# A change to a kernel

A Trainium2 kernel in Tile for eight cores. Each change is traced through the code before it is run; then its result is given, and at the end why.

## The inputs

From the reference program:

~~~python
D_MODEL = 1024
BATCH = 1
SEQ = 1024
DEPTH = 1
D_MIX = D_MODEL
D_FOX = D_MIX // 2
D_RET = D_MIX - D_FOX
FOX_HEADS = 8
FOX_HEAD_DIM = D_FOX // FOX_HEADS
RET_HEADS = 4
RET_HEAD_DIM = D_RET // RET_HEADS
D_FF = 2816
BLOCK_Q = 128
RET_CHUNK = 128
ROPE_BASE = 10000.0
LN_EPS = 1e-5
N_MOD = 9
DEEPNORM_ALPHA = (2.0 * DEPTH) ** 0.25
DEEPNORM_BETA = (8.0 * DEPTH) ** -0.25
FFN_RES_WEIGHT = 0.5
SPLITS = [D_FOX, 2 * D_FOX, 3 * D_FOX, 3 * D_FOX + FOX_HEADS,
          3 * D_FOX + FOX_HEADS + D_RET, 3 * D_FOX + FOX_HEADS + 2 * D_RET,
          3 * D_FOX + FOX_HEADS + 3 * D_RET]
D_IN_PROJ = 3 * D_FOX + FOX_HEADS + 4 * D_RET
kernel_name = "fox_retnet_hymba_macaron_deepnorm_adaln"
_first_inputs = setup_float32
_narrow_inputs = setup_float32
~~~

The reference program's inputs, by name, type and shape, before any split over the cores:

~~~text
x: bfloat16 [1, 1024, 1024]
c: bfloat16 [1, 1024]
w_ada: bfloat16 [1, 1024, 9216]
b_ada: bfloat16 [1, 9216]
ffn1_w_gate: bfloat16 [1, 1024, 2816]
ffn1_w_up: bfloat16 [1, 1024, 2816]
ffn1_w_down: bfloat16 [1, 2816, 1024]
ln1_g: bfloat16 [1, 1024]
ln1_b: bfloat16 [1, 1024]
w_in: bfloat16 [1, 1024, 3592]
fox_b_f: bfloat16 [1, 8]
ret_gn_g: bfloat16 [1, 512]
ret_gn_b: bfloat16 [1, 512]
w_o: bfloat16 [1, 1024, 1024]
ln2_g: bfloat16 [1, 1024]
ln2_b: bfloat16 [1, 1024]
ffn2_w_gate: bfloat16 [1, 1024, 2816]
ffn2_w_up: bfloat16 [1, 1024, 2816]
ffn2_w_down: bfloat16 [1, 2816, 1024]
ln3_g: bfloat16 [1, 1024]
ln3_b: bfloat16 [1, 1024]
~~~

## The kernel

This version passes the check below.

~~~python
from contextlib import ExitStack
import numpy as np
import ml_dtypes
from concourse import bass, mybir
from concourse.libnrt import (
    PhysicalAddress,
    get_dma_mask_from_physical,
    logical_to_physical_core_id,
)
BF = mybir.dt.bfloat16
F32 = mybir.dt.float32
ALU = mybir.AluOpType
ACTF = mybir.ActivationFunctionType
AX = mybir.AxisListType
POOL = mybir.EngineType.Pool
D = 1024
P = 128
KT = 8
FF = 1408
MT = 11
HD = 64
EPS = 1e-5
ALPHA = 2.0 ** 0.25
NEG = -1e30
FCH = [(0, 256), (256, 384), (640, 384), (1024, 384)]
PE, ACT, DVE, SP = (
    mybir.EngineType.PE,
    mybir.EngineType.Activation,
    mybir.EngineType.DVE,
    mybir.EngineType.SP,
)
PKW = 652
TABW = 288
def input_shard_spec():
    ax = ("core_a", "core_b", "hbm")
    return {
        "c": (None, ax),
        "w_ada": (None, ax, None),
        "ffn1_w_gate": (None, None, "hbm"),
        "ffn1_w_up": (None, None, "hbm"),
        "ffn1_w_down": (None, "hbm", None),
        "ffn2_w_gate": (None, None, "hbm"),
        "ffn2_w_up": (None, None, "hbm"),
        "ffn2_w_down": (None, "hbm", None),
        "ret_gn_g": (None, "hbm"),
        "ret_gn_b": (None, "hbm"),
    }
def const_table():
    i = np.arange(P)
    ident = np.eye(P)
    trineg = np.where(i[None, :] <= i[:, None], 0.0, NEG)
    tri = (i[:, None] <= i[None, :]).astype(np.float64)
    sel = (i[:, None] % 32 == np.arange(4)[None, :]).astype(np.float64)
    t = np.concatenate([ident, tri, trineg, sel], axis=1)
    return t.astype(ml_dtypes.bfloat16)
def core_table():
    out = np.zeros((8, P, TABW), np.float32)
    inv = (10000.0 ** (-np.arange(64, dtype=np.float32) / 64)).astype(np.float32)
    for r in range(8):
        g, h = r // 2, r % 2
        t = out[r]
        for b, ch in enumerate((g, 7 - g)):
            pos = (ch * P + np.arange(P)).astype(np.float32)
            ang = (pos[:, None] * inv[None, :]).astype(np.float32).astype(np.float64)
            t[:, b * 128 : b * 128 + 64] = np.cos(ang)
            t[:, b * 128 + 64 : b * 128 + 128] = np.sin(ang)
            i = ch * P + np.arange(P, dtype=np.float64) - 512.0
            for hh in range(2):
                gam = 1.0 - 2.0 ** (-5.0 - (2 * h + hh))
                t[:, 256 + 2 * b + hh] = gam ** (-i) * 128 ** -0.5
                t[:, 260 + 2 * b + hh] = gam**i
                t[:, 264 + 2 * b + hh] = 0.5 * gam ** (2 * i)
            n, o = ((3, 0), (7, 3))[b]
            for c in range(n):
                t[:, 268 + o + c] = 1.0 if c < ch else 0.0
                t[:, 278 + o + c] = 0.0 if c < ch else NEG
    return out
def phys_of_rank(arm, rank):
    base = arm.logical - arm.logical % 8
    return logical_to_physical_core_id(base + rank, arm.node_id_4, trn_type="TRN2")
def take(mask, taken, n):
    free = [e for e in range(16) if (mask >> e) & 1 and not (taken >> e) & 1]
    assert len(free) >= n, (mask, taken, n)
    return sum(1 << e for e in free[:n])
def fan_out(cc, me, dests, per):
    pinned = {}
    taken = 0
    order = sorted(dests, key=lambda d: bin(get_dma_mask_from_physical(me, d[0])).count("1"))
    for d in order:
        m = take(get_dma_mask_from_physical(me, d[0]), taken, per)
        taken |= m
        pinned[d[0]] = m
    return pinned
def pair_send(tc, cc, out, in_, sem):
    for arm in tc.SwitchCoreId([POOL], n=128):
        me = arm.pa.phys
        p = PhysicalAddress.from_phys(me ^ 1)
        mask = get_dma_mask_from_physical(me, me ^ 1) & 0xFFFF
        cc.remote_dma_fused(
            [
                bass.RemoteDMATransfer(
                    dma_engine_mask=mask,
                    src=in_,
                    dst=bass.Dst(out, rid=p.rid, pnc=p.pnc, write_sem=sem.sem),
                )
            ]
        )
def group_send(tc, cc, in_, sem, ranks_of, slot_of, per):
    for arm in tc.SwitchCoreId([POOL], n=256):
        me = arm.pa.phys
        rank = arm.logical % 8
        out = slot_of(rank)
        dests = [(phys_of_rank(arm, r), out, in_) for r in ranks_of(rank)]
        masks = fan_out(cc, me, dests, per)
        tr = []
        for ph, o, i_ in dests:
            pa = PhysicalAddress.from_phys(ph)
            tr.append(
                bass.RemoteDMATransfer(
                    dma_engine_mask=masks[ph],
                    src=i_,
                    dst=bass.Dst(o, rid=pa.rid, pnc=pa.pnc, write_sem=sem.sem),
                )
            )
        cc.remote_dma_fused(tr)
def kernel(tc, ins, outs):
    nc = tc.nc
    out = outs[0]
    pid = nc.partition_id()
    g = pid // 2
    hp = pid % 2
    cst_d = nc.inline_tensor(const_table(), name="cst_tab")
    tab_d = nc.inline_tensor(core_table(), name="core_tab")
    def after(later, earlier):
        tc.add_manual_dep(
            later.ins,
            earlier.ins.name,
            mybir.DependencyInfo(mybir.DependencyClass.Sync, mybir.DependencyReason.DATA),
            reason="paced load",
        )
    with ExitStack() as es:
        sb = es.enter_context(tc.sbuf_pool(name="sb", bufs=1))
        wp = es.enter_context(tc.sbuf_pool(name="wp", bufs=1))
        rp = es.enter_context(tc.sbuf_pool(name="rp", bufs=1))
        wk = es.enter_context(tc.sbuf_pool(name="wk", bufs=1))
        ps = es.enter_context(tc.psum_pool(name="ps", bufs=1))
        def mm(dt=F32, shape=None):
            return ps.tile(shape or [P, 512], dt, name="mmt", tag="mm", bufs=4)
        rm = [rp.tile([P, 8, n], F32, name=f"rm{n}") for n in (16, 24, 32)]
        rpr = [[rp.tile([P, D], BF, name=f"rpr{s}{b}") for b in range(2)] for s in range(2)]
        rpr.append(rpr[0])
        rpk = [rp.tile([P, 4, PKW], BF, name=f"rpk{b}") for b in range(2)]
        rst = [rp.tile([P, 4, 256], BF, name=f"rst{b}") for b in range(2)]
        finall = rp.tile([P, 8, D], BF, name="finall")
        adab = finall[:].rearrange("p a b -> p (a b)")
        shared = [t[:] for t in rm] + [t[:] for r in rpr[:2] for t in r] + [t[:] for t in rpk + rst] + [finall[:]]
        cc = es.enter_context(
            tc.collective(replica_groups=[list(range(8))], shared_outs=shared, sems=24)
        )
        sems = list(cc.sems)
        es.enter_context(tc.manual_schedule(engines={PE, ACT, DVE, SP, POOL}))
        def sem():
            return sems.pop(0)
        paced = []
        def wload(out_, in_, lag=2, first=None):
            i = nc.sync.dma_start(out=out_, in_=in_)
            if first is not None:
                after(i, first)
            elif len(paced) >= lag:
                after(i, paced[-lag])
            paced.append(i)
            return i
        cin = sb.tile([P, 1], BF, name="cin")
        nc.sync.dma_start(out=cin[:], in_=ins["c"][0, :].unsqueeze(1))
        ada = sb.tile([P, 2048], BF, name="ada", tag="ff")
        nc.sync.dma_start(out=ada[:], in_=ins["w_ada"][0, :, 0:2048])
        cst = sb.tile([P, 388], BF, name="cst")
        nc.scalar.dma_start(out=cst[:], in_=cst_d[:, :])
        ident = cst[:, 0:128]
        tri = cst[:, 128:256]
        trineg = cst[:, 256:384]
        vrow = sb.tile([104, P], BF, name="vrow")
        nc.scalar.dma_start(out=vrow[0:72, :], in_=ins["b_ada"][0, :].rearrange("(a b) -> a b", b=P))
        xr = [sb.tile([P, D], BF, name=f"xr{b}", tag=f"xa{b}") for b in range(2)]
        row = [g * 128, (7 - g) * 128]
        for b in range(2):
            nc.sync.dma_start(out=xr[b][:], in_=ins["x"][0, bass.ds(row[b], 128), :])
        cact = sb.tile([P, 1], BF, name="cact")
        nc.scalar.activation(cact[:], cin[:], ACTF.Silu)
        for j, n in enumerate(("ln1_g", "ln1_b", "ln2_g", "ln2_b")):
            nc.scalar.dma_start(
                out=vrow[72 + 8 * j : 80 + 8 * j, :], in_=ins[n][0, :].rearrange("(a b) -> a b", b=P)
            )
        tab = sb.tile([P, TABW], F32, name="tab")
        nc.scalar.dma_start(out=tab[:], in_=tab_d[bass.ds(pid, 1), :, :].squeeze(0))
        def gu_tile(i):
            return wp.tile([P, 2, KT, FCH[i][1]], BF, name=f"gu{i}", tag=f"gu{i}")
        def load_gu(tag, t, i, first=None, parts=(0, 1)):
            c0, cs = FCH[i]
            for j in parts:
                n = ("gate", "up")[j]
                src = ins[f"{tag}_w_{n}"][0, :, c0 : c0 + cs].rearrange("(k p) c -> p k c", p=P)
                wload(t[:, j, :, :], src, first=first if j == parts[0] else None)
        def lk(gu, j, k, m):
            c = m * P
            for (c0, cs), w in zip(FCH, gu):
                if c0 <= c < c0 + cs:
                    return w[:, j, k, c - c0 : c - c0 + P]
        def load_dn(tag):
            dw = []
            for n in range(2):
                d = wp.tile([P, MT, 512], BF, name=f"dw{n}", tag=f"dw{n}")
                src = ins[f"{tag}_w_down"][0, :, n * 512 : n * 512 + 512].rearrange("(m p) c -> p m c", p=P)
                for m0, m1 in ((0, 6), (6, 11)):
                    wload(d[:, m0:m1, :], src[:, m0:m1, :])
                dw.append(d)
            return dw
        brow = {}
        def load_brow(q):
            for n in ("g", "b"):
                t = sb.tile([P, D], BF, name=f"br{q}{n}", tag=f"br{q % 2}{n}")
                wload(t[:], ins[f"ln{q}_{n}"][0, :].partition_broadcast(P))
                brow[q, n] = t
        gu1 = [gu_tile(i) for i in range(4)]
        load_gu("ffn1", gu1[0], 0, parts=(0,))
        mod = sb.tile([P, 72], F32, name="mod")
        vcol = sb.tile([P, 104], F32, name="vcol")
        c0s = (0, 16, 40, 72)
        def ada_mm(q, src):
            n = c0s[q + 1] - c0s[q]
            p = mm()
            for j in range(n):
                nc.tensor.matmul(p[:, j : j + 1], src[:, j * P : (j + 1) * P], cact[:], start=True, stop=True)
            t = sb.tile([P, n], F32, name=f"adap{q}")
            cp = nc.vector.tensor_copy(t[:], p[:, 0:n])
            s = sem()
            group_send(tc, cc, t[:], s, lambda r: list(range(8)), lambda r: rm[q][:, r, :], 2)
            cc.wait_inc(s, 16, acquire=[rm[q][:]])
            return cp
        def ada_sum(q):
            c0, c1 = c0s[q], c0s[q + 1]
            nc.vector.tensor_reduce(mod[:, c0:c1], rm[q][:].rearrange("p r f -> p f r"), axis=AX.X, op=ALU.add)
            nc.vector.tensor_tensor(mod[:, c0:c1], mod[:, c0:c1], vcol[:, c0:c1], ALU.add)
        gb = {}
        AB = {}
        modb = sb.tile([P, 72], BF, name="modb")
        def gate_rows(q, c0, scale):
            t = sb.tile([P, D], BF, name=f"gb{q}")
            nc.vector.tensor_copy(modb[:, c0 : c0 + 8], mod[:, c0 : c0 + 8])
            for n in range(2):
                p = mm()
                for k in range(4):
                    col = c0 + n * 4 + k
                    nc.tensor.matmul(
                        p[:, k * P : (k + 1) * P],
                        modb[:, col : col + 1].to_broadcast([P, P]),
                        ident,
                        start=True,
                        stop=True,
                    )
                nc.scalar.mul(t[:, n * 512 : (n + 1) * 512], p[:], scale)
            gb[q] = t
        def ln_cols(q, sh, sc, lg):
            a = sb.tile([P, 8], F32, name=f"lnA{q}")
            b = sb.tile([P, 8], F32, name=f"lnB{q}")
            s_ = sb.tile([P, 8], F32, name=f"lnS{q}")
            nc.vector.tensor_scalar(s_[:], mod[:, sc : sc + 8], 1.0, None, ALU.add)
            nc.vector.tensor_tensor(a[:], s_[:], vcol[:, lg : lg + 8], ALU.mult)
            nc.vector.tensor_tensor(b[:], s_[:], vcol[:, lg + 8 : lg + 16], ALU.mult)
            nc.vector.tensor_tensor(b[:], b[:], mod[:, sh : sh + 8], ALU.add)
            AB[q] = (a, b)
        cp0 = ada_mm(0, ada)
        load_gu("ffn1", gu1[0], 0, first=cp0, parts=(1,))
        for i in range(1, 4):
            load_gu("ffn1", gu1[i], i)
        wload(adab[:, 0:3072], ins["w_ada"][0, :, 2048:5120])
        W1 = load_dn("ffn1")
        for c0 in (3072, 5120):
            wload(adab[:, c0 : c0 + 2048], ins["w_ada"][0, :, c0 + 2048 : c0 + 4096])
        load_brow(1)
        xT = sb.tile([P, KT, 256], BF, name="xT", tag="hx")
        for b in range(2):
            p = mm(BF, [P, KT, P])
            for k in range(KT):
                nc.tensor.transpose(p[:, k, :], xr[b][:, k * P : (k + 1) * P], ident)
            (nc.vector.tensor_copy if b == 0 else nc.scalar.copy)(xT[:, :, b * P : (b + 1) * P], p[:])
        vp = mm(BF, [P, 1024])
        nc.tensor.transpose(vp[:, 0:104], vrow[:], ident[0:104, 0:104])
        nc.scalar.copy(vcol[:], vp[:, 0:104])
        ada_sum(0)
        sc1 = sb.tile([P, 8], F32, name="sc1")
        nc.vector.tensor_scalar(sc1[:], mod[:, 8:16], 1.0, None, ALU.add)
        hT1 = sb.tile([P, KT, 256], BF, name="hT1", tag="hh")
        for k in range(KT):
            if k % 4 != 3:
                nc.vector.tensor_scalar(
                    hT1[:, k, :], xT[:, k, :], sc1[:, k : k + 1], mod[:, k : k + 1], ALU.mult, ALU.add
                )
            else:
                nc.scalar.activation(
                    hT1[:, k, :], xT[:, k, :], ACTF.Identity, bias=mod[:, k : k + 1], scale=sc1[:, k : k + 1]
                )
        diag = sb.tile([P, 10, P], BF, name="diag")
        m01 = sb.tile([P, 10], BF, name="m01")
        nc.gpsimd.memset(adab[:, 7168:8192], 0.0)
        nc.gpsimd.tensor_copy(m01[:], tab[:, 268:278])
        for c in range(10):
            nc.gpsimd.tensor_scalar(diag[:, c, :], ident, tab[:, 268 + c : 269 + c], None, ALU.mult)
        lfx = []
        for b in range(2):
            t = sb.tile([P, 2, 4, 32], BF, name=f"lfx{b}")
            nc.gpsimd.memset(t[:], 0.0)
            lfx.append(t)
            nc.gpsimd.tensor_scalar(xr[b][:], xr[b][:], ALPHA, None, ALU.mult)
        ff1 = sb.tile([P, MT, 256], BF, name="ff1", tag="ff")
        for m in range(9):
            if m == 8:
                ada_mm(1, adab[:, 0:3072])
            p = mm()
            for j in range(2):
                for k in range(KT):
                    nc.tensor.matmul(
                        p[:, j * 256 : j * 256 + 256], lk(gu1, j, k, m), hT1[:, k, :], start=k == 0, stop=k == KT - 1
                    )
            t = wk.tile([P, 256], BF, name="sil", bufs=3)
            nc.scalar.activation(t[:], p[:, 0:256], ACTF.Silu)
            nc.vector.tensor_tensor(ff1[:, m, :], t[:], p[:, 256:512], ALU.mult)
        def gate_up(gu, hT, ff, b, m0, nm, tanh):
            p = mm()
            for i in range(nm):
                for j in range(2):
                    for k in range(KT):
                        nc.tensor.matmul(
                            p[:, (j * nm + i) * P : (j * nm + i + 1) * P],
                            lk(gu, j, k, m0 + i),
                            hT[:, k, b * P : (b + 1) * P],
                            start=k == 0,
                            stop=k == KT - 1,
                        )
            w = nm * P
            t = wk.tile([P, 256], BF, name="sil", bufs=3)
            if tanh:
                th = wk.tile([P, 256], F32, name="tng", tag="f1k", bufs=4)
                nc.scalar.activation(th[:, 0:w], p[:, 0:w], ACTF.Tanh, scale=0.5)
                nc.vector.scalar_tensor_tensor(t[:, 0:w], th[:, 0:w], 1.0, p[:, 0:w], ALU.add, ALU.mult)
            else:
                nc.scalar.activation(t[:, 0:w], p[:, 0:w], ACTF.Silu)
            nc.vector.tensor_tensor(
                ff[:, m0 : m0 + nm, b * P : (b + 1) * P],
                t[:, 0:w].rearrange("p (a b) -> p a b", a=nm),
                p[:, w : 2 * w].rearrange("p (a b) -> p a b", a=nm),
                ALU.mult,
            )
        gate_up(gu1, hT1, ff1, 0, 9, 2, False)
        wi = ins["w_in"][0, :, :].rearrange("(k p) c -> p k c", p=P)
        win = []
        for i, (parts, n) in enumerate(
            (
                (((1024, 256), (1536, 4)), 260),
                (((0, 256), (512, 256)), 512),
                (((1544, 256), (2056, 256)), 512),
                (((2568, 256), (3080, 256)), 512),
            )
        ):
            t = wp.tile([P, KT, n], BF, name=f"win{i}", tag=f"gu{i}")
            off = 0
            for base, w in parts:
                wload(t[:, :, off : off + w], wi[:, :, bass.ds(hp * w + base, w)])
                off += w
            win.append(t)
        wvl, wqk, wrq, wrv = win
        gnb = sb.tile([P, 2, 256], BF, name="gnb")
        nc.sync.dma_start(out=gnb[:, 0, :], in_=ins["ret_gn_g"][0, :].partition_broadcast(P))
        nc.sync.dma_start(out=gnb[:, 1, :], in_=ins["ret_gn_b"][0, :].partition_broadcast(P))
        bfc = sb.tile([P, 4], BF, name="bfc")
        nc.sync.dma_start(out=bfc[:], in_=ins["fox_b_f"][0, bass.ds(hp * 4, 4)].partition_broadcast(P))
        wo = wp.tile([P, 4, D], BF, name="wo")
        for j in range(2):
            wload(
                wo[:, 2 * j : 2 * j + 2, :],
                ins["w_o"][0, bass.ds(hp * 256 + 512 * j, 256), :].rearrange("(a p) c -> p a c", p=P),
            )
        load_brow(2)
        def rsqrt_half(v, n):
            y = wk.tile([P, n], F32, name=f"rsq{n}", bufs=2)
            t = wk.tile([P, n], F32, name=f"rst{n}", bufs=2)
            i32 = mybir.dt.int32
            nc.vector.tensor_scalar(
                y[:].bitcast(i32), v[:].bitcast(i32), -0.5, float(0x5F3759DF - (1 << 22)), ALU.mult, ALU.add
            )
            for _ in range(2):
                if n == 1:
                    nc.vector.scalar_tensor_tensor(t[:], y[:], v[:], y[:], ALU.mult, ALU.mult)
                else:
                    nc.vector.tensor_tensor(t[:], y[:], y[:], ALU.mult)
                    nc.vector.tensor_tensor(t[:], t[:], v[:], ALU.mult)
                nc.vector.scalar_tensor_tensor(y[:], t[:], 1.5, y[:], ALU.subtract, ALU.mult)
            return y
        class Red:
            def __init__(self, stage, b, resid):
                self.stage, self.b, self.resid = stage, b, resid
                self.s = wk.tile([P, D], BF, name="spart", bufs=2)
                self.y = wk.tile([P, D], BF, name="ysum", bufs=2)
                self.rv = rpr[stage][b]
                self.st = wk.tile([P, 2, 6], F32, name="bnst", bufs=2)
                self.halves = []
            def part(self, n, nmm, lhs, rhs):
                p = mm()
                for i in range(nmm):
                    nc.tensor.matmul(p[:], lhs(i), rhs(i, n), start=i == 0, stop=i == nmm - 1)
                sl = slice(n * 512, (n + 1) * 512)
                nc.vector.tensor_tensor(self.s[:, sl], p[:], gb[self.stage][:, sl], ALU.mult)
                sm = sem()
                pair_send(tc, cc, self.rv[:, sl], self.s[:, sl], sm)
                cc.wait_inc(sm, 16, acquire=[self.rv[:, sl]])
                nc.vector.tensor_tensor(self.y[:, sl], self.resid[:, sl], self.s[:, sl], ALU.add)
            def half_norm(self, n):
                sl = slice(n * 512, (n + 1) * 512)
                nc.vector.tensor_tensor(self.y[:, sl], self.y[:, sl], self.rv[:, sl], ALU.add)
                self.halves.append(n)
                return nc.vector.bn_stats(self.st[:, n, :], self.y[:, sl])
            def norm(self, cols=None):
                y, st = self.y, self.st
                for n in range(2):
                    if n not in self.halves:
                        self.half_norm(n)
                ag = wk.tile([P, 2], F32, name="bnag", bufs=2)
                nc.vector.bn_aggr(ag[:], st[:].rearrange("p a b -> p (a b)"))
                v = wk.tile([P, 1], F32, name="vhalf", bufs=2)
                nc.vector.tensor_scalar(v[:], ag[:, 1:2], 0.5, 0.5 * EPS, ALU.mult, ALU.add)
                r = rsqrt_half(v, 1)
                w = D if cols is None else 512
                z = wk.tile([P, w], BF, name="zn", bufs=2, tag="zn" if cols is None else "qkraw")
                src = y[:] if cols is None else y[:, cols]
                nc.vector.tensor_scalar(z[:], src, ag[:, 0:1], r[:], ALU.subtract, ALU.mult)
                return z
        def next_h(q, b, z, hT):
            A, B = AB[q]
            dv, ac = (0, 1, 2, 3, 4), (5, 6, 7)
            pp = {}
            for ks in (dv, ac):
                p = mm(BF, [P, KT, P])
                for k in ks:
                    nc.tensor.transpose(p[:, k, :], z[:, k * P : (k + 1) * P], ident)
                pp[ks] = p
            for k in dv:
                nc.vector.tensor_scalar(
                    hT[:, k, b * P : (b + 1) * P], pp[dv][:, k, :], A[:, k : k + 1], B[:, k : k + 1], ALU.mult, ALU.add
                )
            for k in ac:
                nc.scalar.activation(
                    hT[:, k, b * P : (b + 1) * P], pp[ac][:, k, :], ACTF.Identity, bias=B[:, k : k + 1], scale=A[:, k : k + 1]
                )
        def affine(dst, z, q):
            nc.vector.tensor_tensor(dst, z[:], brow[q, "g"][:], ALU.mult)
            nc.vector.tensor_tensor(dst, dst, brow[q, "b"][:], ALU.add)
        def scale_brow(q):
            for n in ("g", "b"):
                nc.vector.tensor_scalar(brow[q, n][:], brow[q, n][:], ALPHA, None, ALU.mult)
        ada_sum(1)
        gate_rows(0, 16, 0.5)
        ln_cols(0, 24, 32, 72)
        hT2 = sb.tile([P, KT, 256], BF, name="hT2", tag="hx")
        x2 = [sb.tile([P, D], BF, name=f"x2{b}") for b in range(2)]
        R = [Red(0, b, xr[b]) for b in range(2)]
        def down1(b, n):
            R[b].part(n, MT, lambda i: ff1[:, i, b * P : (b + 1) * P], lambda i, n: W1[n][:, i, :])
        down1(0, 0)
        down1(0, 1)
        gate_up(gu1, hT1, ff1, 1, 9, 2, False)
        scale_brow(1)
        R[0].half_norm(0)
        down1(1, 0)
        zA = R[0].norm()
        next_h(0, 0, zA, hT2)
        down1(1, 1)
        W2 = load_dn("ffn2")
        qT, pk, rqT, rv, stt, sgs, rgx = [], [], [], [], [], [], []
        for b in range(2):
            pk.append(sb.tile([P, PKW], BF, name=f"pk{b}"))
            qT.append(sb.tile([P, 2, P], BF, name=f"qT{b}"))
            rqT.append(sb.tile([P, 2, 2, P], BF, name=f"rqkT{b}"))
            rv.append(sb.tile([P, 256], BF, name=f"rv{b}"))
            rgx.append(sb.tile([P, 256], BF, name=f"rgx{b}"))
            stt.append(sb.tile([P, 256], BF, name=f"st{b}"))
            sgs.append(sb.tile([P, 2, 256], BF, name=f"sg{b}"))
        def vaug(t):
            return t[:, 256:516].rearrange("p (h d) -> p h d", h=4)
        for b in range(2):
            nc.gpsimd.memset(vaug(pk[b])[:, :, 64:65], 1.0)
        qrs = [None, None]
        quad = lambda r: [2 * q + r % 2 for q in range(4)]
        def hs(b, k):
            return hT2[:, k, b * P : (b + 1) * P]
        nlfs = [None, None]
        def ip1(b):
            p1 = mm()
            for k in range(KT):
                nc.tensor.matmul(p1[:, 0:260], hs(b, k), wvl[:, k, :], start=k == 0, stop=k == KT - 1)
            xl = wk.tile([P, 4], F32, name="xl")
            nc.vector.tensor_tensor(xl[:], p1[:, 256:260], bfc[:], ALU.add)
            nlf = wk.tile([P, 4], F32, name="nlf")
            nc.scalar.activation(nlf[:], xl[:], ACTF.Softplus, scale=-1.0)
            nc.scalar.copy(vaug(pk[b])[:, :, 0:64], p1[:, 0:256].rearrange("p (h d) -> p h d", h=4))
            nlfs[b] = nlf
        def ip1b(b):
            nlf = nlfs[b]
            lp = pk[b][:, 516:524].rearrange("p (s h) -> p s h", s=2)
            nc.vector.tensor_copy(lp[:, 0, :], nlf[:])
            nc.vector.tensor_tensor(lp[:, 1, :], nlf[:], lp[:, 0, :], ALU.subtract)
            for s in range(2):
                nc.vector.tensor_copy(lfx[b][:, s, :, 0:4], lp[:, s, :].unsqueeze(1).to_broadcast([P, 4, 4]))
        def ip2(b):
            p2 = mm()
            for j in (2, 3, 0, 1):
                for k in range(KT):
                    nc.tensor.matmul(
                        p2[:, j * P : (j + 1) * P], wqk[:, k, j * P : (j + 1) * P], hs(b, k), start=k == 0, stop=k == KT - 1
                    )
            nc.scalar.copy(pk[b][:, 0:256], p2[:, 256:512])
            nc.scalar.mul(qT[b][:].rearrange("p a b -> p (a b)"), p2[:, 0:256], HD**-0.5)
        def ip2b(b):
            pkb = pk[b]
            pn = mm()
            for s in range(2):
                nc.tensor.matmul(
                    pn[:, 0:128], lfx[b][:, s, :, :].rearrange("p a b -> p (a b)"), tri, start=s == 0, stop=s == 1
                )
            ncv = pkb[:, 524:652]
            nc.vector.tensor_copy(ncv, pn[:, 0:128])
            for o in (32, 96):
                nc.vector.tensor_tensor(ncv[o : o + 32, :], pn[o : o + 32, 0:128], ncv[o : o + 32, :], ALU.subtract)
            sm = sem()
            group_send(
                tc, cc, pkb[:], sm, quad,
                (lambda r: rpk[0][:, r // 2, :]) if b == 0 else (lambda r: rpk[1][:, 3 - r // 2, :]),
                4,
            )
            cc.wait_inc(sm, 16, acquire=[rpk[b][:]])
        def ip3(b):
            p3 = mm()
            for k in range(KT):
                nc.tensor.matmul(p3[:], hs(b, k), wrq[:, k, :], start=k == 0, stop=k == KT - 1)
            qk = wk.tile([P, 4, P], BF, name="qkraw", bufs=2)
            nc.scalar.copy(qk[:, 0:2, :].rearrange("p a b -> p (a b)"), p3[:, 0:256])
            for hh in range(2):
                nc.scalar.mul(
                    qk[:, 2 + hh, :], p3[:, 256 + hh * P : 384 + hh * P], tab[:, 256 + 2 * b + hh : 257 + 2 * b + hh]
                )
            cosb = tab[:, b * 128 : b * 128 + 64].unsqueeze(1).to_broadcast([P, 4, 64])
            sinb = tab[:, b * 128 + 64 : b * 128 + 128].unsqueeze(1).to_broadcast([P, 4, 64])
            qr = wk.tile([P, 4, P], BF, name="qrot", bufs=2)
            t1, t2 = qk[:, :, 0:64], qk[:, :, 64:128]
            for eng, tag, u, w, op, o in (
                (nc.vector, "rtd", t1, t2, ALU.subtract, qr[:, :, 0:64]),
                (nc.gpsimd, "rtp", t2, t1, ALU.add, qr[:, :, 64:128]),
            ):
                ta = wk.tile([P, 4, 64], F32, name=tag + "a", tag="f1k", bufs=4)
                tb = wk.tile([P, 4, 64], F32, name=tag + "b", tag="f1k", bufs=4)
                eng.tensor_tensor(ta[:], u, cosb, ALU.mult)
                eng.tensor_tensor(tb[:], w, sinb, ALU.mult)
                eng.tensor_tensor(o, ta[:], tb[:], op)
            qrs[b] = qr
        def ip4(b):
            p4 = mm()
            for k in range(KT):
                nc.tensor.matmul(p4[:], hs(b, k), wrv[:, k, :], start=k == 0, stop=k == KT - 1)
            nc.scalar.copy(rv[b][:], p4[:, 0:256])
            nc.scalar.copy(rgx[b][:], p4[:, 256:512])
        def ip5(b):
            qr = qrs[b]
            pst = mm()
            for hh in range(2):
                nc.tensor.matmul(
                    pst[:, hh * P : (hh + 1) * P], qr[:, 2 + hh, :], rv[b][:, hh * P : (hh + 1) * P], start=True, stop=True
                )
            pt = mm(BF, [P, 4, P])
            for j in range(4):
                nc.tensor.transpose(pt[:, j, :], qr[:, j, :], ident)
            nc.scalar.copy(stt[b][:], pst[:, 0:256])
            sm = sem()
            group_send(
                tc, cc, stt[b][:], sm, quad,
                (lambda r: rst[0][:, r // 2, :]) if b == 0 else (lambda r: rst[1][:, 3 - r // 2, :]),
                4,
            )
            cc.wait_inc(sm, 16, acquire=[rst[b][:]])
            nc.vector.tensor_copy(rqT[b][:].rearrange("p a b c -> p (a b) c"), pt[:])
        def gate(b):
            t = wk.tile([P, 256], F32, name="tnh", tag="f1k", bufs=4)
            nc.scalar.activation(t[:], rgx[b][:], ACTF.Tanh, scale=0.5)
            sg = wk.tile([P, 256], BF, name="sgt", bufs=2)
            nc.vector.scalar_tensor_tensor(sg[:], t[:], 1.0, rgx[b][:], ALU.add, ALU.mult)
            nc.gpsimd.tensor_tensor(sgs[b][:, 0, :], sg[:], gnb[:, 0, :], ALU.mult)
            nc.gpsimd.tensor_tensor(sgs[b][:, 1, :], sg[:], gnb[:, 1, :], ALU.mult)
        mixs = [sb.tile([P, 512], BF, name=f"mix{b}") for b in range(2)]
        mixT = [sb.tile([P, 4, P], BF, name=f"mixT{b}") for b in range(2)]
        slots = [[(0, c) for c in range(3)], [(0, c) for c in range(4)] + [(1, c) for c in range(3)]]
        runs = [[(0, 3, 0)], [(0, 4, 0), (4, 3, 1)]]
        class Att:
            def __init__(self, b):
                self.b = b
                self.ns = len(slots[b])
                self.sp, self.pe, self.pT = {}, {}, {}
                self.po = None
            def bias(self):
                b, ns = self.b, self.ns
                mo = 3 * b
                pt = mm()
                for c in range(ns - 1, -1, -1):
                    t, s_ = slots[b][c]
                    w = m01[:, mo + c : mo + c + 1].to_broadcast([P, P])
                    for s in range(2):
                        nc.tensor.matmul(
                            pt[:, 0 : 4 * (c + 1)],
                            w,
                            rpk[t][:, s_, 516 + 4 * s : 520 + 4 * s].unsqueeze(1).to_broadcast([P, c + 1, 4]),
                            start=c == ns - 1 and s == 0,
                            stop=c == 0 and s == 1,
                        )
                bo = wk.tile([P, ns, 4], F32, name="bo", bufs=2)
                nc.vector.scalar_tensor_tensor(
                    bo[:],
                    pt[:, 0 : 4 * ns].rearrange("p (c h) -> p c h", h=4),
                    -1.0,
                    tab[:, 278 + mo : 278 + mo + ns].unsqueeze(2).to_broadcast([P, ns, 4]),
                    ALU.mult,
                    ALU.add,
                )
                bm = wk.tile([P, ns, 4], BF, name="bm", bufs=2)
                nc.vector.tensor_copy(bm[:], bo[:])
                for o in (32, 96):
                    r = slice(o, o + 32)
                    nc.vector.tensor_tensor(bm[r, :, :], bo[r, :, :], bm[r, :, :], ALU.subtract)
                self.bm = bm
            def score(self, h):
                b, ns = self.b, self.ns
                pr, ho = h // 2, (h % 2) * 64
                q = qT[b][ho : ho + 64, pr, :]
                sp = ps.tile([P, 8, P], F32, name="spt", tag="s", bufs=2)
                sel = cst[ho : ho + 64, 384 + h : 385 + h].to_broadcast([64, P])
                o = sp[:, ns, :]
                nc.tensor.matmul(o, ident, trineg, start=True, stop=False)
                nc.tensor.matmul(o, q, pk[b][ho : ho + 64, pr * P : (pr + 1) * P], start=False, stop=False)
                nc.tensor.matmul(o, sel, pk[b][ho : ho + 64, 524:652], start=False, stop=True)
                for s0, n, t in runs[b]:
                    o = sp[:, s0 : s0 + n, :]
                    nc.tensor.matmul(o, q, rpk[t][ho : ho + 64, 0:n, pr * P : (pr + 1) * P], start=True, stop=False)
                    nc.tensor.matmul(o, sel, rpk[t][ho : ho + 64, 0:n, 524:652], start=False, stop=False)
                    nc.tensor.matmul(
                        o,
                        cst[ho : ho + 64, 384:385].to_broadcast([64, P]),
                        self.bm[ho : ho + 64, s0 : s0 + n, h].unsqueeze(2).to_broadcast([64, n, P]),
                        start=False,
                        stop=True,
                    )
                nm = wk.tile([P, 1], F32, name="nm", bufs=2)
                nc.vector.tensor_reduce(
                    nm[:], sp[:, 0 : ns + 1, :].rearrange("p c k -> p (c k)"), axis=AX.X, op=ALU.max, negate=True
                )
                pe = wk.tile([P, 8, P], BF, name="pexp", bufs=2)
                nc.scalar.activation(pe[:, 0 : ns + 1, :], sp[:, 0 : ns + 1, :], ACTF.Exp, bias=nm[:])
                self.pe[h] = pe
            def turn(self, h):
                ns = self.ns
                pe = self.pe[h]
                pT = wk.tile([P, 8, P], BF, name="pT", bufs=2)
                for c0 in range(0, ns + 1, 4):
                    ptp = mm(BF, [P, 8, P])
                    for c in range(4):
                        nc.tensor.transpose(ptp[:, c, :], pe[:, c0 + c, :], ident)
                    (nc.scalar.copy if c0 == 0 else nc.vector.tensor_copy)(pT[:, c0 : c0 + 4, :], ptp[:, 0:4, :])
                self.pT[h] = pT
            def value(self, h):
                b, ns = self.b, self.ns
                if self.po is None:
                    self.po = mm()
                for c in range(ns + 1):
                    v = (
                        pk[b][:, 256 + h * 65 : 321 + h * 65]
                        if c == ns
                        else rpk[slots[b][c][0]][:, slots[b][c][1], 256 + h * 65 : 321 + h * 65]
                    )
                    nc.tensor.matmul(
                        self.po[:, h * 65 : (h + 1) * 65], self.pT[h][:, c, :], v, start=c == 0, stop=c == ns
                    )
            def finish(self):
                b, ns = self.b, self.ns
                den = wk.tile([P, 4], F32, name="den", bufs=2)
                po = self.po[:, 0:260].rearrange("p (h d) -> p h d", h=4)
                nc.vector.reciprocal(den[:], po[:, :, 64])
                nc.vector.tensor_tensor(
                    mixs[b][:, 0:256].rearrange("p (h d) -> p h d", h=4),
                    po[:, :, 0:64],
                    den[:].unsqueeze(2).to_broadcast([P, 4, 64]),
                    ALU.mult,
                )
        sTs, states = [None, None], [None, None]
        def ret_state(b):
            sl = slots[b]
            psS = mm()
            for c, (t, s_) in enumerate(sl):
                nc.tensor.matmul(
                    psS[:, 0:256], diag[:, 3 * b + c, :], rst[t][:, s_, :], start=c == 0, stop=c == len(sl) - 1
                )
            psT = mm()
            for hh in range(2):
                nc.tensor.matmul(
                    psT[:, hh * P : (hh + 1) * P], rqT[b][:, 1, hh, :], rqT[b][:, 0, hh, :], start=True, stop=True
                )
            state = wk.tile([P, 2, P], BF, name="state", bufs=2)
            nc.scalar.copy(state[:].rearrange("p a b -> p (a b)"), psS[:, 0:256])
            sT = wk.tile([P, 2, P], BF, name="sTm", bufs=2)
            nc.vector.tensor_tensor(
                sT[:], psT[:, 0:256].rearrange("p (a b) -> p a b", a=2), tri.unsqueeze(1).to_broadcast([P, 2, P]), ALU.mult
            )
            sTs[b], states[b] = sT, state
        def ret_out(b):
            sT, state = sTs[b], states[b]
            pro = mm()
            for hh in range(2):
                o = pro[:, hh * P : (hh + 1) * P]
                nc.tensor.matmul(o, sT[:, hh, :], rv[b][:, hh * P : (hh + 1) * P], start=True, stop=False)
                nc.tensor.matmul(o, rqT[b][:, 0, hh, :], state[:, hh, :], start=False, stop=True)
            ag = wk.tile([P, 2, 2], F32, name="gag", bufs=2)
            sts = []
            for hh in range(2):
                st = wk.tile([P, 6], F32, name="gst", bufs=2)
                nc.vector.bn_stats(st[:], pro[:, hh * P : (hh + 1) * P])
                sts.append(st)
            for hh in range(2):
                nc.vector.bn_aggr(ag[:, hh, :], sts[hh][:])
            v = wk.tile([P, 2], F32, name="gr", bufs=2)
            nc.vector.tensor_tensor(v[:], ag[:, :, 1], tab[:, 264 + 2 * b : 266 + 2 * b], ALU.mult)
            nc.vector.tensor_scalar(v[:], v[:], 0.5 * EPS, None, ALU.add)
            r = rsqrt_half(v, 2)
            nc.vector.tensor_tensor(r[:], r[:], tab[:, 260 + 2 * b : 262 + 2 * b], ALU.mult)
            z = wk.tile([P, 256], BF, name="gnz", bufs=2)
            for hh in range(2):
                nc.vector.tensor_scalar(
                    z[:, hh * P : (hh + 1) * P],
                    pro[:, hh * P : (hh + 1) * P],
                    ag[:, hh, 0:1],
                    r[:, hh : hh + 1],
                    ALU.subtract,
                    ALU.mult,
                )
            nc.gpsimd.tensor_tensor(z[:], z[:], sgs[b][:, 0, :], ALU.mult)
            nc.gpsimd.tensor_tensor(mixs[b][:, 256:512], z[:], sgs[b][:, 1, :], ALU.add)
        def mix_turn(b):
            for j in (2, 0):
                p = mm(BF, [P, 4, P])
                for i in range(2):
                    nc.tensor.transpose(p[:, i, :], mixs[b][:, (j + i) * P : (j + i + 1) * P], ident)
                (nc.vector.tensor_copy if j == 0 else nc.scalar.copy)(mixT[b][:, j : j + 2, :], p[:, 0:2, :])
        def mix_out(b):
            r = Red(1, b, x2[b])
            for n in range(2):
                r.part(n, 4, lambda i: mixT[b][:, i, :], lambda i, n: wo[:, i, n * 512 : n * 512 + 512])
            return r
        ip1(0)
        R[1].half_norm(0)
        R[1].half_norm(1)
        ip2(0)
        zB = R[1].norm()
        ip1b(0)
        ip3(0)
        ip2b(0)
        ip4(0)
        next_h(0, 1, zB, hT2)
        ip5(0)
        nc.vector.tensor_scalar(gnb[:], gnb[:], 0.5, None, ALU.mult)
        ada_mm(2, adab[:, 3072:7168])
        ip1(1)
        affine(x2[0][:], zA, 1)
        ip1b(1)
        affine(x2[1][:], zB, 1)
        load_brow(3)
        ip2(1)
        ip2b(1)
        A_, B_ = Att(0), Att(1)
        A_.bias()
        A_.score(0)
        ada_sum(2)
        ln_cols(1, 48, 56, 88)
        ip3(1)
        A_.score(1)
        ip4(1)
        gu2 = [gu_tile(i) for i in range(4)]
        for i in range(4):
            load_gu("ffn2", gu2[i], i)
        A_.turn(0)
        A_.score(2)
        A_.value(0)
        gate_rows(1, 40, 1.0)
        ip5(1)
        A_.turn(1)
        A_.score(3)
        A_.value(1)
        ret_state(0)
        gate(0)
        A_.turn(2)
        A_.value(2)
        B_.bias()
        ret_out(0)
        A_.turn(3)
        B_.score(0)
        A_.value(3)
        A_.finish()
        gate(1)
        B_.score(1)
        mix_turn(0)
        RA = mix_out(0)
        B_.turn(0)
        B_.score(2)
        B_.value(0)
        ret_state(1)
        B_.turn(1)
        B_.score(3)
        B_.value(1)
        RA.half_norm(0)
        RA.half_norm(1)
        scale_brow(2)
        hT3 = sb.tile([P, KT, 256], BF, name="hT3", tag="hh")
        x3 = [sb.tile([P, D], BF, name=f"x3{b}", tag=f"xa{b}") for b in range(2)]
        zA = RA.norm()
        ret_out(1)
        B_.turn(2)
        next_h(1, 0, zA, hT3)
        B_.value(2)
        B_.turn(3)
        ff2 = sb.tile([P, MT, 256], BF, name="ff2", tag="ff")
        def gu(b, pair):
            gate_up(gu2, hT3, ff2, b, 2 * pair, min(2, MT - 2 * pair), True)
        gu(0, 0)
        B_.value(3)
        B_.finish()
        gu(0, 1)
        mix_turn(1)
        gate_rows(2, 64, 0.25)
        RB = mix_out(1)
        affine(x3[0][:], zA, 2)
        def down(b):
            r = Red(2, b, x3[b])
            for n in range(2):
                r.part(n, MT, lambda i: ff2[:, i, b * P : (b + 1) * P], lambda i, n: W2[n][:, i, :])
            return r
        hcols = bass.ds(hp * 512, 512)
        def final(b, z):
            nc.vector.tensor_tensor(z[:], z[:], brow[3, "g"][:, hcols], ALU.mult)
            nc.vector.tensor_tensor(z[:], z[:], brow[3, "b"][:, hcols], ALU.add)
            sm = sem()
            fb = finall[:, 4 * b : 4 * b + 4, :]
            for arm in tc.SwitchCoreId([POOL], n=256):
                me, rank = arm.pa.phys, arm.logical % 8
                ph = phys_of_rank(arm, 0)
                pa = PhysicalAddress.from_phys(ph)
                slot = 4 * b + (rank // 2 if b == 0 else 3 - rank // 2)
                c0 = rank % 2 * 512
                cc.remote_dma_fused(
                    [
                        bass.RemoteDMATransfer(
                            dma_engine_mask=take(get_dma_mask_from_physical(me, ph), 0, 8),
                            src=z[:],
                            dst=bass.Dst(finall[:, slot, c0 : c0 + 512], rid=pa.rid, pnc=pa.pnc, write_sem=sm.sem),
                        )
                    ]
                )
                if rank == 0:
                    cc.wait_inc(sm, 64, acquire=[fb])
            return fb
        def store(b, fb):
            return nc.sync.dma_start(
                out=out[0, 512 * b : 512 * b + 512, :].rearrange("(s p) c -> p s c", p=P), in_=fb
            )
        for i in range(2, 4):
            gu(0, i)
        RB.half_norm(0)
        RB.half_norm(1)
        zB = RB.norm()
        gu(0, 4)
        next_h(1, 1, zB, hT3)
        gu(0, 5)
        RA = down(0)
        affine(x3[1][:], zB, 2)
        for i in range(2):
            gu(1, i)
        RA.half_norm(0)
        RA.half_norm(1)
        zA = RA.norm(hcols)
        gu(1, 2)
        fA = final(0, zA)
        for i in range(3, 6):
            gu(1, i)
        RB = down(1)
        RB.half_norm(0)
        last = RB.half_norm(1)
        after(store(0, fA), last)
        zB = RB.norm(hcols)
        store(1, final(1, zB))
~~~

## The check

Each version is built for the chip and then run in the instruction-level simulator with its race detector on. The run must end, and the outputs must be finite and agree with the reference within bounds. A version can fail by a data race, a semaphore race, a deadlock, NaN or inf, wrong values, a read of memory that it has not written, or a refusal by the build. The simulator fills memory that was never written with NaN and refuses most reads of bytes that still belong to an earlier tile. Tile gives a tile its slot at its first write; tiles of one tag take their slots in the order in which the code first writes them, while other ready work may be reordered; a deadlock over slots is found when the kernel is built.

## Change 1, to the kernel above

~~~diff
--- before.py
+++ after.py
@@ -203,7 +203,7 @@
                 wload(t[:, j, :, :], src, first=first if j == parts[0] else None)
         def lk(gu, j, k, m):
             c = m * P
-            for (c0, cs), w in zip(FCH, gu):
+            for (c0, cs), w in zip(FCH, [gu[i] for i in range(4)]):
                 if c0 <= c < c0 + cs:
                     return w[:, j, k, c - c0 : c - c0 + P]
         def load_dn(tag):
@@ -385,16 +385,16 @@
             y = wk.tile([P, n], F32, name=f"rsq{n}", bufs=2)
             t = wk.tile([P, n], F32, name=f"rst{n}", bufs=2)
             i32 = mybir.dt.int32
-            nc.vector.tensor_scalar(
+            nc.gpsimd.tensor_scalar(
                 y[:].bitcast(i32), v[:].bitcast(i32), -0.5, float(0x5F3759DF - (1 << 22)), ALU.mult, ALU.add
             )
             for _ in range(2):
-                if n == 1:
-                    nc.vector.scalar_tensor_tensor(t[:], y[:], v[:], y[:], ALU.mult, ALU.mult)
-                else:
-                    nc.vector.tensor_tensor(t[:], y[:], y[:], ALU.mult)
-                    nc.vector.tensor_tensor(t[:], t[:], v[:], ALU.mult)
-                nc.vector.scalar_tensor_tensor(y[:], t[:], 1.5, y[:], ALU.subtract, ALU.mult)
+                for c in range(n):
+                    k = slice(c, c + 1)
+                    nc.gpsimd.tensor_scalar(t[:, k], y[:, k], v[:, k], y[:, k], ALU.mult, ALU.mult)
+                for c in range(n):
+                    k = slice(c, c + 1)
+                    nc.gpsimd.tensor_scalar(y[:, k], t[:, k], 1.5, y[:, k], ALU.subtract, ALU.mult)
             return y
         class Red:
             def __init__(self, stage, b, resid):
@@ -413,9 +413,9 @@
                 sm = sem()
                 pair_send(tc, cc, self.rv[:, sl], self.s[:, sl], sm)
                 cc.wait_inc(sm, 16, acquire=[self.rv[:, sl]])
-                nc.vector.tensor_tensor(self.y[:, sl], self.resid[:, sl], self.s[:, sl], ALU.add)
             def half_norm(self, n):
                 sl = slice(n * 512, (n + 1) * 512)
+                nc.vector.tensor_tensor(self.y[:, sl], self.resid[:, sl], self.s[:, sl], ALU.add)
                 nc.vector.tensor_tensor(self.y[:, sl], self.y[:, sl], self.rv[:, sl], ALU.add)
                 self.halves.append(n)
                 return nc.vector.bn_stats(self.st[:, n, :], self.y[:, sl])
@@ -427,7 +427,7 @@
                 ag = wk.tile([P, 2], F32, name="bnag", bufs=2)
                 nc.vector.bn_aggr(ag[:], st[:].rearrange("p a b -> p (a b)"))
                 v = wk.tile([P, 1], F32, name="vhalf", bufs=2)
-                nc.vector.tensor_scalar(v[:], ag[:, 1:2], 0.5, 0.5 * EPS, ALU.mult, ALU.add)
+                nc.gpsimd.tensor_scalar(v[:], ag[:, 1:2], 0.5, 0.5 * EPS, ALU.mult, ALU.add)
                 r = rsqrt_half(v, 1)
                 w = D if cols is None else 512
                 z = wk.tile([P, w], BF, name="zn", bufs=2, tag="zn" if cols is None else "qkraw")
@@ -470,10 +470,12 @@
         gate_up(gu1, hT1, ff1, 1, 9, 2, False)
         scale_brow(1)
         R[0].half_norm(0)
+        R[0].half_norm(1)
+        zA = R[0].norm()
         down1(1, 0)
-        zA = R[0].norm()
+        down1(1, 1)
         next_h(0, 0, zA, hT2)
-        down1(1, 1)
+        ada_mm(2, adab[:, 3072:7168])
         W2 = load_dn("ffn2")
         qT, pk, rqT, rv, stt, sgs, rgx = [], [], [], [], [], [], []
         for b in range(2):
@@ -665,11 +667,11 @@
                 ns = self.ns
                 pe = self.pe[h]
                 pT = wk.tile([P, 8, P], BF, name="pT", bufs=2)
-                for c0 in range(0, ns + 1, 4):
-                    ptp = mm(BF, [P, 8, P])
-                    for c in range(4):
-                        nc.tensor.transpose(ptp[:, c, :], pe[:, c0 + c, :], ident)
-                    (nc.scalar.copy if c0 == 0 else nc.vector.tensor_copy)(pT[:, c0 : c0 + 4, :], ptp[:, 0:4, :])
+                ptp = mm(BF, [P, 8, P])
+                for c in range(ns + 1):
+                    nc.tensor.transpose(ptp[:, c, :], pe[:, c, :], ident)
+                cp = nc.vector.tensor_copy if h % 2 == 0 else nc.scalar.copy
+                cp(pT[:, 0 : ns + 1, :], ptp[:, 0 : ns + 1, :])
                 self.pT[h] = pT
             def value(self, h):
                 b, ns = self.b, self.ns
@@ -731,10 +733,10 @@
             for hh in range(2):
                 nc.vector.bn_aggr(ag[:, hh, :], sts[hh][:])
             v = wk.tile([P, 2], F32, name="gr", bufs=2)
-            nc.vector.tensor_tensor(v[:], ag[:, :, 1], tab[:, 264 + 2 * b : 266 + 2 * b], ALU.mult)
-            nc.vector.tensor_scalar(v[:], v[:], 0.5 * EPS, None, ALU.add)
+            nc.gpsimd.tensor_tensor(v[:], ag[:, :, 1], tab[:, 264 + 2 * b : 266 + 2 * b], ALU.mult)
+            nc.gpsimd.tensor_scalar(v[:], v[:], 0.5 * EPS, None, ALU.add)
             r = rsqrt_half(v, 2)
-            nc.vector.tensor_tensor(r[:], r[:], tab[:, 260 + 2 * b : 262 + 2 * b], ALU.mult)
+            nc.gpsimd.tensor_tensor(r[:], r[:], tab[:, 260 + 2 * b : 262 + 2 * b], ALU.mult)
             z = wk.tile([P, 256], BF, name="gnz", bufs=2)
             for hh in range(2):
                 nc.vector.tensor_scalar(
@@ -762,83 +764,94 @@
         R[1].half_norm(0)
         R[1].half_norm(1)
         ip2(0)
+        ip1b(0)
         zB = R[1].norm()
-        ip1b(0)
         ip3(0)
+        ip4(0)
         ip2b(0)
-        ip4(0)
         next_h(0, 1, zB, hT2)
         ip5(0)
         nc.vector.tensor_scalar(gnb[:], gnb[:], 0.5, None, ALU.mult)
-        ada_mm(2, adab[:, 3072:7168])
         ip1(1)
+        ip1b(1)
+        A_, B_ = Att(0), Att(1)
+        ip2(1)
+        ip2b(1)
+        A_.bias()
+        gu2 = {}
+        def next_gu(i):
+            gu2[i] = gu_tile(i)
+            load_gu("ffn2", gu2[i], i)
+        next_gu(0)
+        next_gu(1)
+        units = [(A_, h) for h in range(4)] + [(B_, h) for h in range(4)]
+        def S(u):
+            units[u][0].score(units[u][1])
+        def T(u):
+            units[u][0].turn(units[u][1])
+        def V(u):
+            units[u][0].value(units[u][1])
+        S(0)
+        ip3(1)
+        next_gu(2)
+        ret_state(0)
+        S(1)
         affine(x2[0][:], zA, 1)
-        ip1b(1)
+        ip4(1)
+        next_gu(3)
+        T(0)
+        S(2)
+        ada_sum(2)
+        ln_cols(1, 48, 56, 88)
+        ret_out(0)
+        ip5(1)
+        gate_rows(1, 40, 1.0)
+        T(1)
+        S(3)
+        V(0)
+        gate(0)
+        B_.bias()
+        T(2)
+        S(4)
+        V(1)
         affine(x2[1][:], zB, 1)
         load_brow(3)
-        ip2(1)
-        ip2b(1)
-        A_, B_ = Att(0), Att(1)
-        A_.bias()
-        A_.score(0)
-        ada_sum(2)
-        ln_cols(1, 48, 56, 88)
-        ip3(1)
-        A_.score(1)
-        ip4(1)
-        gu2 = [gu_tile(i) for i in range(4)]
-        for i in range(4):
-            load_gu("ffn2", gu2[i], i)
-        A_.turn(0)
-        A_.score(2)
-        A_.value(0)
-        gate_rows(1, 40, 1.0)
-        ip5(1)
-        A_.turn(1)
-        A_.score(3)
-        A_.value(1)
-        ret_state(0)
-        gate(0)
-        A_.turn(2)
-        A_.value(2)
-        B_.bias()
-        ret_out(0)
-        A_.turn(3)
-        B_.score(0)
-        A_.value(3)
+        T(3)
+        V(2)
+        S(5)
+        V(3)
         A_.finish()
+        mix_turn(0)
+        T(4)
+        RA = mix_out(0)
+        S(6)
         gate(1)
-        B_.score(1)
-        mix_turn(0)
-        RA = mix_out(0)
-        B_.turn(0)
-        B_.score(2)
-        B_.value(0)
         ret_state(1)
-        B_.turn(1)
-        B_.score(3)
-        B_.value(1)
+        T(5)
+        S(7)
+        V(4)
+        ret_out(1)
         RA.half_norm(0)
         RA.half_norm(1)
         scale_brow(2)
         hT3 = sb.tile([P, KT, 256], BF, name="hT3", tag="hh")
         x3 = [sb.tile([P, D], BF, name=f"x3{b}", tag=f"xa{b}") for b in range(2)]
+        T(6)
+        V(5)
         zA = RA.norm()
-        ret_out(1)
-        B_.turn(2)
+        T(7)
+        V(6)
         next_h(1, 0, zA, hT3)
-        B_.value(2)
-        B_.turn(3)
+        V(7)
+        B_.finish()
         ff2 = sb.tile([P, MT, 256], BF, name="ff2", tag="ff")
         def gu(b, pair):
             gate_up(gu2, hT3, ff2, b, 2 * pair, min(2, MT - 2 * pair), True)
         gu(0, 0)
-        B_.value(3)
-        B_.finish()
+        mix_turn(1)
         gu(0, 1)
-        mix_turn(1)
+        RB = mix_out(1)
         gate_rows(2, 64, 0.25)
-        RB = mix_out(1)
         affine(x3[0][:], zA, 2)
         def down(b):
             r = Red(2, b, x3[b])
~~~

### Trace

1. Hunks in order.
 - `lk`: zips `FCH` with `[gu[i] for i in range(4)]`.
 - `rsqrt_half`: every op moves to `nc.gpsimd`, one column at a time, on tiles `rsq{n}`, `rst{n}`.
 - `Red.part`/`half_norm`: the `resid + s` add into `y` moves into `half_norm` (tags `spart`, `ysum`).
 - `norm`: `v` is now computed on gpsimd.
 - Stage 0: `R[0].half_norm(1)` and `R[0].norm()` come before `down1(1, 0)`; `ada_mm(2, ...)` comes earlier (`adab`, `rm[2]`, one semaphore).
 - `turn`: one `mm` tile and one copy in place of groups of four.
 - `ret_out`: four-column statistics work goes to gpsimd.
 - The schedule: `ip*`, `gu2` loads, `S/T/V`, `ret_state`, `ret_out`, `gate`, `affine`, `mix_*` are reordered (tags `mm`, `s`, `pexp`, `pT`, `zn`, `gu0`..`gu3`, tiles `sgs`, `gb`, `x2`).

2. `lk` and the dict `gu2`. For `gu1`, a list, indexing gives the same four tiles. For `gu2 = {}`, keys 0 to 3 are set by `next_gu(0)` to `next_gu(3)`, all before `gu(0, 0)`. This closes.

3. `rsqrt_half` on gpsimd. Are the operands legal? `y`, `t`, `v` are SBUF tiles, and `ag` and `tab` are SBUF too, so no PSUM operand reaches gpsimd. `tensor_scalar(t[:, k], y[:, k], v[:, k], y[:, k], mult, mult)` gives y·v·y, equal to both old branches. The second gives (t − 1.5)·y. For n = 2, all `t` columns are written before the `y` columns change. Both pointer scalars are fp32. The Trainium skill's GPSIMD page warns that Pool instructions are not a barrier between Q7 cores, but each core here reads only its own partitions, and Tile supplies the waits. The seed line keeps its operands. Values hold.

4. `half_norm`. It reads `self.s` and `self.resid` later than before. `R[b]` reads `xr[b]`, whose tag `xa{b}` is next taken by `x3[b]`, written at `affine(x3[0], zA, 2)` and after; both `R` norms are coded far earlier. Stage 1 reads `x2[0]` at `RA.half_norm`, after `affine(x2[0], zA, 1)`; `x2[1]` at `RB.half_norm`, after `affine(x2[1], zB, 1)`. `spart` has two slots: `R[0].s`, `R[1].s` are finished before `mix_out(0)`; RA's and RB's before `down(0)` and `down(1)`, whose first writes follow `RB.half_norm(1)`. No slot waits on a later line.

5. Receive buffers. `rpr[2]` is `rpr[0]`, so a stage-2 send overwrites what the peer read at stage 0. The peer's stage-0 `half_norm` is coded before its stage-1 `part` on the same manually ordered DVE, and its stage-1 send is awaited before the stage-2 send. That chain is unchanged.

6. `ada_mm(2)`. It reads `adab[:, 3072:7168]`, loaded by the two `wload`s of 2048 columns at 3072 and 5120, coded before. It needs 32·128 = 4096 columns: exact. Its `sem()` pops earlier on every core alike. Semaphores in all: 3 + 12 + 2 + 2 + 2 = 21, and `sems=24`.

7. `turn`. `mm(BF, [P, 8, P])` is 8·128·2 = 2048 bytes, one bank. For A, ns + 1 = 4; for B, 8. The copy covers exactly the transposed columns, and `value` reads c = 0..ns. This closes.

8. Slots of `pexp` and `pT`, two each. Order: S0 S1 T0 S2 T1 S3 V0 T2 S4 V1 T3 V2 S5 V3 T4 S6 T5 S7 V4 T6 V5 T7 V6 V7. S2 follows T0, S3 follows T1, S7 follows T5. T2 follows V0, T3 follows V1, T5 follows V3, T6 follows V4, T7 follows V5. Every reuse has its last reader coded first. `bm`: A's last reader is S3 and `B_.bias()` comes after. `zn`: stage-0 `zA` and `zB` are consumed by the two `affine` calls before `RA.norm()`. `mm` has four slots: `po` holds one, and at most two others are live together. No slot cycle shows.

9. Weight slots. `next_gu(0)` and `next_gu(1)` follow `ip1(1)` and `ip2(1)`; `next_gu(2)` follows `ip3(1)`; `next_gu(3)` follows `ip4(1)`. These are the last readers of `wvl`, `wqk`, `wrq`, `wrv`. `load_brow(3)` follows `affine(x2[1], zB, 1)`, the last reader of `brow[1, ...]`. Closed.

10. Moved readers of modulation data: `ada_sum(2)`, `ln_cols(1, ...)` and `gate_rows(1, ...)` precede `mix_out(0)` and `next_h(1, ...)`; `gate_rows(2, ...)` precedes `down(0)`. Closed.

11. Retention side for b = 0. `ret_state(0)` needs `rst[0]` and `rqT[0]`, from `ip5(0)`, coded earlier. `ret_out(0)` ends with `nc.gpsimd.tensor_tensor(z[:], z[:], sgs[b][:, 0, :], ALU.mult)` and an add of `sgs[b][:, 1, :]`. Who writes `sgs[0]` first? Its only writers are the two gpsimd lines of `gate(b)`, `nc.gpsimd.tensor_tensor(sgs[b][:, 0, :], sg[:], gnb[:, 0, :], ALU.mult)` and its twin; the tile has no memset. The old order was `ret_state(0)`, `gate(0)`, ..., `ret_out(0)`. The new order is `ret_out(0)`, `ip5(1)`, `gate_rows(1, 40, 1.0)`, `T(1)`, `S(3)`, `V(0)`, `gate(0)`.

12. Could anything still put the write first? Dependencies follow the order in which accesses are traced, so the earlier read gets no RAW edge to the later write; the later write would get a WAR edge. Reader and writer are both on Pool, listed in `manual_schedule(engines={PE, ACT, DVE, SP, POOL})`, so Pool keeps the coded order. `sgs[0]` therefore has no written bytes, and not even a slot, when `ret_out(0)` reads it. This holds on every core.

13. For b = 1, `gate(1)` comes after S(6), before `ret_state(1)` and `ret_out(1)`; that half is sound.

14. Weighing: the other moves close. The one fault, certain on every schedule, is the read of `sgs[0]` in `ret_out(0)` ahead of its only writer, `gate(0)`. NaN in `mixs[0][:, 256:512]` would only be its consequence, so the forecast is a read of memory never written, met first.

Verdict before the run: it reads memory that it has not written, or goes out of bounds (chance of passing: 3 in 100).

### Result

The version read memory that it had not written, or went out of bounds.

~~~text
concourse.bass_interp.WorkerFailure: Worker process crashed during simulation: 1 (exit code 1), 2 (exit code 1), 3 (exit code 1), 4 (exit code 1), 5 (exit code 1), 7 (exit code 1), 8 (exit code 1)
Worker 1 raised RuntimeError: Attempt to read data for sbuf tensor sg0_2025 (id: 94) accessed memory that's uninitialized
(The other workers' errors are in this exception's `raised`, and on stderr.)
~~~

## Trying a fix

Steps 11 and 12 found this fault. Tensor `sg0_2025` in worker 1's message is the tile `sg0`, that is `sgs[0]`, which `ret_out(0)` reads ahead of `gate(0)`. The repair only has to code `gate(0)` before `ret_out(0)`; step 13 clears `sgs[1]`.

~~~diff
--- before.py
+++ after.py
@@ -804,4 +804,5 @@
         ada_sum(2)
         ln_cols(1, 48, 56, 88)
+        gate(0)
         ret_out(0)
         ip5(1)
@@ -810,5 +811,4 @@
         S(3)
         V(0)
-        gate(0)
         B_.bias()
         T(2)
~~~

`gate(0)` needs only `rgx[0]` from `ip4(0)` and the halved `gnb`, both coded earlier, and its `f1k` slot comes from `ip3` tiles whose readers precede it. Both halves of `sgs[0]` are then written before Pool reads them. It takes no PSUM slot and no semaphore, and SBUF totals stay. The remaining risk is a fault hidden so far in the Pool `rsqrt_half` or in the reordered schedule; the slot orders recount cleanly, so a pass is likely. Chance of passing: 82 in 100.

The patched version passed the check.

The run confirms that coding `gate(0)` before `ret_out(0)` closes the read, and that no second fault stood behind it in the simulator; the patched version was not run on a chip. The patch cures the fault. It gives up only the change's late place for `gate(0)`, after `V(0)`, so its Pool multiplies now stand ahead of those of `ret_out(0)`. `gate(1)` needs no mending.

## Why change 1 failed

A dependency runs from an access coded earlier to one coded later, so a read coded ahead of the tile's sole writer gets no edge to it. The message bears this out: it names `sg0` as read while still unwritten. The first kernel was protected by `gate(0)` standing before `ret_out(0)`.

A chip would be harmed too (not run): the retention half of `mixs[0]` would be formed from whatever bytes lay in that memory.

The trace in hindsight. Steps 11 and 12 decided it. Step 1 is false at "four-column statistics work": the lines moved in `ret_out` write `v` and `r`, which have two columns each; nothing rests on that count. It is also false at "one column at a time" for every op of `rsqrt_half`: the seed line still works on all `n` columns of `y` at once, and only the two lines in the loop go by column. Nothing rests on that either. Step 8's "at most two others are live together" holds in the coded order: `ip5` with `pst` and `pt`, `next_h` with two transposes and `ret_state` with `psS` and `psT` hold two each, and no call holds more besides `po`. Step 5 holds too: `rpr[2]` is `rpr[0]`. Recounted: 21 semaphores against `sems=24`, 4096 columns, 2048 bytes; all hold. The patched version settles the doubts about slots at the build, and those about moved reads for the simulator only.

To carry over. When a schedule reorders helper calls, list for each tile the calls that write it and those that read it, and check that the write each read needs is still coded before that read, for each block index separately.
